# A change to a kernel

A Trainium2 kernel in raw Bass. Each change is traced through the code before it is run; then its result is given, and at the end why.

## The inputs

From the reference program:

~~~python
D_MODEL = 1024
BATCH = 1
SEQ = 256
DEPTH = 1
DEC_BATCH = 1
DEC_SEQ = 1024
PAST_LEN = 512
GRID_W = 64
HEAD_DIM = 64
ATTN_SCALE = HEAD_DIM ** -0.5
EPS = 1e-6
NA_HEADS = 8
NA_WIDTH = NA_HEADS * HEAD_DIM
NA_KH = 8
NA_KW = 16
NA_QCB = 16
NA_KCB = 32
NA_NCB = GRID_W // NA_QCB
WA_Q_HEADS = 8
WA_KV_HEADS = 2
WA_GROUP = WA_Q_HEADS // WA_KV_HEADS
WA_WIDTH = WA_Q_HEADS * HEAD_DIM
WA_KV_WIDTH = WA_KV_HEADS * HEAD_DIM
WINDOW = 128
WA_BLOCK = 128
ROPE_HALF = HEAD_DIM // 2
ROPE_BASE = 10000.0
IN_SPLITS = (NA_WIDTH, NA_WIDTH, NA_WIDTH, NA_WIDTH,
             WA_WIDTH, WA_KV_WIDTH, WA_KV_WIDTH, WA_WIDTH,
             D_MODEL, D_MODEL)
D_IN = 4 * NA_WIDTH + 2 * WA_WIDTH + 2 * WA_KV_WIDTH + 2 * D_MODEL
kernel_name = "hybrid_natten_swa_diffusion_step"
_drawn_inputs = setup_inputs
def setup_inputs(seed: int = 0) -> dict:
    key = jax.random.key(seed)
    ks = jax.random.split(key, 20)
    f32 = jnp.float32
    nrm = lambda k, shp, s: jax.random.normal(k, shp, f32) * s
    return {
        "x_prompt": nrm(ks[0], (BATCH, SEQ, D_MODEL), 1.0),
        "x_sample": nrm(ks[1], (DEC_BATCH, DEC_SEQ, D_MODEL), 1.0),
        "cache_a_k": nrm(ks[2], (DEC_BATCH, DEPTH, PAST_LEN, NA_HEADS, HEAD_DIM), 1.0),
        "cache_a_v": nrm(ks[3], (DEC_BATCH, DEPTH, PAST_LEN, NA_HEADS, HEAD_DIM), 1.0),
        "cache_b_k": nrm(ks[4], (DEC_BATCH, DEPTH, PAST_LEN, WA_KV_HEADS, HEAD_DIM), 1.0),
        "cache_b_v": nrm(ks[5], (DEC_BATCH, DEPTH, PAST_LEN, WA_KV_HEADS, HEAD_DIM), 1.0),
        "c": nrm(ks[6], (DEC_BATCH, D_MODEL), 1.0),
        "c_ctx": nrm(ks[7], (D_MODEL,), 1.0),
        "w_ada": nrm(ks[8], (DEPTH, D_MODEL, 3 * D_MODEL), D_MODEL ** -0.5),
        "b_ada": nrm(ks[9], (DEPTH, 3 * D_MODEL), 0.02),
        "w_in": nrm(ks[10], (DEPTH, D_MODEL, D_IN), D_MODEL ** -0.5),
        "rpb_a": nrm(ks[11], (DEPTH, NA_HEADS, 2 * NA_KH - 1, 2 * NA_KW - 1), 0.1),
        "sink_b": nrm(ks[12], (DEPTH, WA_Q_HEADS), 0.5),
        "w_br_a": nrm(ks[13], (DEPTH, NA_WIDTH, D_MODEL), NA_WIDTH ** -0.5),
        "w_br_b": nrm(ks[14], (DEPTH, WA_WIDTH, D_MODEL), WA_WIDTH ** -0.5),
        "w_out": nrm(ks[15], (DEPTH, D_MODEL, D_MODEL), D_MODEL ** -0.5),
        "final_norm_g": 1.0 + nrm(ks[16], (D_MODEL,), 0.02),
    }
def setup_inputs(seed=0):
    import zlib
    import numpy as np
    out = dict(_drawn_inputs(seed))
    spreads = {}
    factors = {'cache_a_k': 3.364,
     'cache_a_v': 3.015,
     'cache_b_k': 3.808,
     'cache_b_v': 3.406,
     'rpb_a': 64.0,
     'sink_b': 28.856,
     'final_norm_g': 8.197}
    for name, (base, spread) in spreads.items():
        noise = np.random.default_rng([zlib.crc32(name.encode()), seed]).standard_normal(out[name].shape)
        drawn = base * np.exp(spread * noise) if base else spread * noise
        out[name] = __import__('jax').numpy.asarray(drawn.astype(out[name].dtype))
    for name, factor in factors.items():
        out[name] = (out[name] * factor).astype(out[name].dtype)
    return out
~~~

## The kernel

This version passes the check below. Parts that the changes do not touch are left out, as marked.

~~~python
from contextlib import ExitStack
import numpy as np
import concourse.bass as bass
from concourse import mybir
F32 = mybir.dt.float32
F32R = mybir.dt.float32r
ALU = mybir.AluOpType
ACT = mybir.ActivationFunctionType
AX = mybir.AxisListType
P = 128
D = 1024
KD = D // P
LAT, PROMPT = 1024, 256
TOK = LAT + PROMPT
PAST = 512
HD = 64
# ... lines 17 to 30 left out
PAIRS = 4
# ... lines 32 to 38 left out
UNITS = [(0, 0, 512), (0, 512, 384), (0, 896, 384), (1, 0, 384), (1, 384, 384), (1, 768, 512),
         (2, 0, 384), (2, 384, 384), (2, 768, 256), (2, 1024, 256)]
NU = len(UNITS)
ENDS = [3, 6, 10]
STEPS = 9
SAMPLES = STEPS - 1
CHUNKS = [2] + [4] * SAMPLES
CHUNK0 = [sum(CHUNKS[:s]) for s in range(STEPS)]
NCHUNK = sum(CHUNKS)
def split_mm(eng, out, lhs, rhs, n_k):
    for k in range(n_k):
        for i, (a, b) in enumerate(((0, 0), (0, 1), (1, 0))):
            mm = eng.matmul(out, lhs(a, k), rhs(b, k), start=(k == 0 and i == 0), stop=(k == n_k - 1 and i == 2))
    return mm
def front(nc, io, block, left, right, right_later, ident, scol, hm, wv, wkb, wt, wraw, craw, w_in, w_hi, w_lo):
# ... lines 54 to 97 left out
    def ring_wait(eng, n):
        eng.wait_ge(ring_in[n % RING], 16 * (n // RING + 1))
# ... lines 100 to 110 left out
    def _(sp):
# ... lines 112 to 115 left out
        def load_ada(half, k):
# ... lines 117 to 119 left out
            elif n >= SCALE and n - RING == KEYS:
                sp.wait_ge(wk_lo, 1)
            elif n >= SCALE:
# ... lines 123 to 138 left out
        def load_tile(n):
            src = (io["w_gate"][0], io["w_q"][0], io["w_ka"][0])[n]
            if n > 0:
                sp.wait_ge(w_lo, n)
            sp.dma_start(wraw[:, :], src).then_inc(w_in, 16)
        def store_v(u):
# ... lines 145 to 154 left out
            sp.dma_start(io["v_d"][t * P:(t + 1) * P, n * 2 * HW:(n + 1) * 2 * HW],
# ... lines 156 to 188 left out
        load_tile(0)
# ... lines 190 to 193 left out
        load_tile(1)
        store_v(GATE_AT + 6)
        store_v(GATE_AT + 7)
        load_tile(2)
        for u in range(16, 2 * TT):
            store_v(u)
            if u == 17:
# ... lines 201 to 203 left out
                for part in range(2):
                    for kv in range(2):
                        sp.dma_start(io["kb_d"][kv, part], kst[kv * HD:(kv + 1) * HD, part, :].bitcast(F32)
# ... lines 207 to 217 left out
    def _(pe):
# ... lines 219 to 243 left out
        def keys_chunk(g, k):
            t0, n = tokens(g)
            pe.wait_ge(lo_done, g * KD + k + 1)
            for i, (a, b) in enumerate(((0, 0), (0, 1), (1, 0))):
# ... lines 248 to 409 left out
    def _(dve):
        def normalise(g):
            t0, n = XG[g]
            dve.wait_ge(rms_done, g + 1)
            dve.reciprocal(rstd[:, t0:t0 + n], rms[:, t0:t0 + n]).then_inc(rstd_done, 1)
            dve.wait_ge(rstd_done, g + 1)
            for t in range(n):
                dve.tensor_scalar(x(g)[:, t, :], x(g)[:, t, :], rstd[:, t0 + t:t0 + t + 1], None, ALU.mult
                                  ).then_inc(xn_done, 1)
# ... lines 419 to 473 left out
        normalise(0)
# ... lines 475 to 494 left out
        normalise(1)
# ... lines 496 to 504 left out
        normalise(2)
# ... lines 506 to 523 left out
def pairs(nc, io, block, hm, ident, wt, wraw, craw, w_in, w_hi, w_lo, tiles, own, counts, earlier_stage, branch, f=None):
    A = branch == "a"
# ... lines 526 to 539 left out
    PROJ = 2 if A else 1
    TILES = PROJ + GPP
    SLOT = [0, 1, 2, 0, 1] if A else [0, 2, 1, 2]
    BEFORE = 3 if A else 3 + 5 * PAIRS
# ... lines 544 to 550 left out
    NG = PROJ * 3
# ... lines 552 to 557 left out
    PROMPT_AT = 5 if A else 1
# ... lines 559 to 564 left out
    (craw_in, c_split, ckh, cvh, s_done, m2_done, m_done, exp_done, r_done, p_done, t_done, hi_done, lo_done, pva_done,
     pvb_done, ot_done, o_done, d_done, g_done) = (counts[n] for n in COUNTS)
    g_out = [counts["g_out0"], counts["g_out1"]]
    proj_done, xa, xd, x_used = sem("proj_done"), sem("xa"), sem("xd"), sem("x_used")
    vw_in, m1_done, o_out = sem("vw_in"), sem("m1_done"), sem("o_out")
# ... lines 570 to 574 left out
    else:
        const_in, band_in, kk_in, m3_done, esk_done, den_done = (
            sem(n) for n in ("const_in", "band_in", "kk_in", "m3_done", "esk_done", "den_done"))
        r_raw, r_swp, r_cos, r_sin, r_rot, nsk_done = (
            sem(n) for n in ("r_raw", "r_swp", "r_cos", "r_sin", "r_rot", "nsk_done"))
        o_out_a, ko_out_a = earlier_stage
    sink_in = counts["sink_in"]
    base = 0 if A else PAIRS
# ... lines 583 to 602 left out
    def chunk_blocks(s):
        if s == 0 and A:
            return [[(2 * h + kb, t) for kb in range(2) for t in range(2)] for h in range(2)]
        if s == 0:
            return [[(2 * h + kb, t) for h in range(2) for t in range(2)] for kb in range(2)]
        if A:
            near = [(4, 0), (5, 0), (4, 1), (6, 0), (5, 1), (6, 1)]
        else:
            near = [(kb, t) for kb in (4, 5, 6) for t in (0, 1)]
# ... lines 612 to 621 stand in the diff
            sp.dma_start(sink[:, :], io["sink"].to_broadcast([P, 8])).then_inc(sink_in, 16)
        else:
            sp.wait_ge(m_done, 2 * STEPS * PAIRS)
            sp.dma_start(cos[:, :], io["cos"]).then_inc(const_in, 16)
            sp.dma_start(sin[:, :], io["sin"]).then_inc(const_in, 16)
        def body(p, last):
            pb = p + base
            def load_tile(n):
                i, ahead, _ = SPLITS[n]
                q = p + ahead
                if last and ahead:
                    src = io["w_br"][n // 2]
                elif i >= PROJ:
                    src = io["w_gate"][(q + base) * GPP + (i - PROJ)]
                elif i == 1:
                    src = io["w_ka"][q]
                else:
                    src = io["w_q"][q + base]
                sp.wait_ge(w_lo, p * TILES + BEFORE + n)
                sp.dma_start(wraw[:, :], src).then_inc(w_in, 16)
            def load_caches():
                for slot in range(2):
                    sp.wait_ge(g_out[slot], pb * (NU // 2) * 16)
                sp.dma_start(craw[:, 0:PAST], io["ck" + branch][p]).then_inc(craw_in, 16)
                sp.dma_start(craw[:, PAST:PAST + 4 * CH * HD], io["cv" + branch][p]).then_inc(craw_in, 16)
            def load_bias(n):
# ... lines 648 to 669 stand in the diff
                        sp.dma_start(vw[:, rg * NCB + j, :].bitcast(F32),
                                     v[4 * rg:4 * rg + 4, KC0[j]:KC0[j] + KC, bass.ds(p * 256, 256)]
                                     ).then_inc(vw_in, 16)
# ... lines 673 to 686 stand in the diff
            if A:
                for n in range(3, 6):
                    load_bias(n)
            load_tile(3)
            if A:
                load_tile(4)
        turns(sp, body)
    @block.gpsimd
    def _(pool):
# ... lines 696 to 704 left out
        with pool.Fori(0, PAIRS) as p:
# ... lines 706 to 720 left out
    def _(pe):
        def body(p, last):
            pb = p + base
            pe.wait_ge(exp_done, pb * 2 * STEPS)
            def project(n):
# ... lines 726 to 730 left out
                if earlier:
                    pe.wait_ge(x_used, p * NG + earlier[-1] + 1)
# ... lines 733 to 735 left out
            def unit(u):
# ... lines 737 to 742 left out
                pe.wait_ge(g_done, pb * NU + u)
                mm = split_mm(pe, d_ps[:, 0:n], lambda a, k: tile(i, a, k), lambda b, k: hm[:, b, k, t0:t0 + n], KD)
                mm.then_inc(d_done, 1)
            def score(s, t, out, rhs, head=None):
                if s == 0:
                    h, q0 = head, LAT + t * P
                elif A:
# ... lines 750 to 752 left out
                cols = lambda ap: ap[..., q0:q0 + P]
                pe.matmul(out, cols(q1[:, h, :]), rhs(h, slice(0, P)), start=True, stop=False)
                return pe.matmul(out, cols(q2[:, h, :]), rhs(h, slice(0, P)), start=False, stop=True)
            def scores(s):
                if s == 0:
                    if A:
# ... lines 759 to 769 stand in the diff
                        for head in range(2):
                            mm = score(s, t, prompt_scores(t, head), lambda h, r: kk[r, h, LAT:TOK], head)
                        continue
                    score(s, t, s_ps[:, 2 * t + s % 2, :], lambda h, r: kc[r, h, :])
                    if A:
                        j = (s - 1) % 4
# ... lines 776 to 780 left out
                mm.then_inc(s_done, 1)
            def transposes(s, c):
                n = CHUNK0[s] + c
                if c == 0:
                    pe.wait_ge(p_done, pb * 2 * STEPS + 2 * s + 2)
                if n >= 2:
                    pe.wait_ge(lo_done, pb * NCHUNK + n - 1)
                for b, (kb, t) in enumerate(chunk_blocks(s)[c]):
                    mm = pe.transpose(t_ps[:, n % 2, b * P:(b + 1) * P], probs_block(s, t, kb), ident[:, :])
# ... lines 790 to 802 stand in the diff
                    work = [(vp[:, kb, 0:P], 4 * kb, 0, 4) for kb in range(2)]
                elif half == 0:
                    h = (s - 1) // 4 if A else 0
                    work = [(vc[:, kb, h, :], 2 * kb, 0, 2) for kb in range(4)]
                elif A:
                    h, j = (s - 1) // 4, (s - 1) % 4
# ... lines 809 to 813 left out
                for n, (v, b0, c0, nb) in enumerate(work):
# ... lines 815 to 820 left out
                mm.then_inc(pvb_done if half else pva_done, 1)
            for n in range(NG):
# ... lines 823 to 844 left out
        turns(pe, body)
    @block.scalar
    def _(act):
        if A:
            for done, count in stored:
                act.wait_ge(done, count)
            act.dma_start(rowm[:, :, :], io["rowmask"]).then_inc(const_in, 16)
            act.dma_start(colm[:, :, :], io["colmask"]).then_inc(const_in, 16)
        else:
            act.dma_start(band[:, :, :], io["band"]).then_inc(band_in, 16)
# ... lines 855 to 861 stand in the diff
                                   scale=QSCALE if A else 1.0).then_inc(ckh, 1)
            def split_values():
                act.activation(vc[:, :, :, 0:HD],
                               craw[:, PAST:PAST + 4 * CH * HD].rearrange("p (b h c) -> p b h c", h=CH, c=HD),
                               ACT.Copy).then_inc(cvh, 1)
            def projected(n):
# ... lines 868 to 870 left out
                act.wait_ge(proj_done, p * NG + n + 1)
# ... lines 872 to 875 left out
                elif A:
                    act.activation(kk[0:HD, 0, tok], bank[0:HD, :], ACT.Copy, scale=QSCALE).then_inc(xa, 1)
                else:
                    if g == 2:
                        act.wait_ge(x_used, p * NG)
                    else:
                        act.wait_ge(r_swp, p * 2 + g)
                    act.activation((rot if g == 2 else raw)[:, 0:tn], bank, ACT.Copy, scale=QSCALE).then_inc(r_raw, 1)
                    if n == PROMPT_AT:
                        exps(0)
                    if g == 2:
                        act.wait_ge(r_raw, p * 3 + n + 1)
# ... lines 888 to 892 left out
            def high(s, chunks):
                for c in chunks:
# ... lines 895 to 899 left out
                    if c == 2:
                        act.wait_ge(pvb_done, pb * SAMPLES + s - 1)
                    act.activation(pt[:, 0, c * 512:c * 512 + cols], t_ps[:, n % 2, 0:cols], ACT.Copy
                                   ).then_inc(hi_done, 1)
            def exps(s):
                for t in range(2):
# ... lines 906 to 910 left out
                    if s == 0:
                        for h in range(2):
# ... lines 913 to 915 left out
                            if h == 1:
                                ex.then_inc(exp_done, 1)
# ... lines 918 to 923 left out
                    act.activation(probs_run(s, t), scores_run(s, t), ACT.Exp, bias=mx[:, t:t + 1], scale=-1.0,
                                   accum_out=den[:, t:t + 1]).then_inc(exp_done, 1)
                    if not A:
                        act.activation(esk[:, t:t + 1], nsk[:, t:t + 1], ACT.Exp, bias=mx[:, t:t + 1], scale=-1.0
                                       ).then_inc(esk_done, 1)
            def gate_out(u):
                b, t0, n = UNITS[u]
                act.wait_ge(g_done, pb * NU + u + 1)
                act.dma_start(io["gates_d"][pb * GPP + b, :, t0:t0 + n], gst[:, u % 2, 0:n]).then_inc(g_out[u % 2], 16)
            def gate(u):
# ... lines 934 to 940 stand in the diff
                i = SPLITS[n][0] if not (last and n == 3) else 2
                act.wait_ge(w_in, (p * TILES + BEFORE + n + 1) * 16)
                if A:
                    sem, value = [(proj_done, p * NG + 3), (proj_done, p * NG + 6), (d_done, pb * NU + ENDS[0]),
                                  (d_done, pb * NU + ENDS[1]), (d_done, pb * NU + ENDS[2])][n]
                else:
                    sem, value = [(d_done, pb * NU), (proj_done, p * NG + 3), (d_done, pb * NU + ENDS[0]),
                                  (d_done, pb * NU + ENDS[1 if last else 2])][n]
                act.wait_ge(sem, value)
                act.activation(wt[:, SLOT[i], 0, :], wraw[:, :], ACT.Copy).then_inc(w_hi, 1)
            def tile_highs(s):
                for n, (_, _, at) in enumerate(SPLITS):
                    if (LAST_AT if last and n == 3 else at) == s:
                        tile_high(n)
            def low_half(s):
                if s == 0:
                    act.wait_ge(pva_done, pb * STEPS + 1)
                else:
                    act.wait_ge(pvb_done, pb * SAMPLES + s)
                act.wait_ge(o_done, pb * STEPS + s)
                cols = 4 * P if s == 0 else 2 * P
                if A and s == 0:
# ... lines 963 to 976 stand in the diff
                act.dma_start(io["new_ak"][p], kout[:, :]).then_inc(ko_out, 16)
            for s in range(STEPS + 1):
                if s == STEPS:
                    gate(s)
                elif s >= 2:
                    low_half(s - 2)
                if s > 0:
# ... lines 984 to 992 stand in the diff
                    low_half(s - 2)
                if s > 0:
                    high(s - 1, range(2, CHUNKS[s - 1]))
                gate_out(s)
                if s < STEPS:
                    tile_highs(s)
# ... lines 999 to 1018 stand in the diff
        turns(act, body)
    @block.vector
    def _(dve):
        if A:
            for done, count in stored:
                dve.wait_ge(done, count)
        else:
            dve.wait_ge(sink_in, 16)
            dve.tensor_scalar(nsink[:, :], sink[:, :], -1.0, None, ALU.mult).then_inc(nsk_done, 1)
            dve.wait_ge(nsk_done, 1)
        def body(p, last):
            pb = p + base
            if not A:
                dve.tensor_copy(nsk[:, :], nsink[:, bass.ds(p * 2, 2)]).then_inc(nsk_done, 1)
# ... lines 1033 to 1044 stand in the diff
            def projected(n):
                _, g, bank = PROJECTED[n]
                t0, tn = GROUPS[g]
                tok, bank = slice(t0, t0 + tn), s_ps[:, bank, 0:tn]
                if A:
                    dve.wait_ge(proj_done, p * NG + n + 1)
                if A and n < 3:
# ... lines 1052 to 1058 left out
                    dve.tensor_tensor(tiled(q2[HD:P, 1, tok]), rows(bank[HD:P, :]), tiled(q1[HD:P, 1, tok]).bitcast(F32),
                                      ALU.subtract).then_inc(x_used, 1)
                elif A:
# ... lines 1062 to 1067 left out
                    for h in range(2):
                        r = slice(h * HD, (h + 1) * HD)
                        last = dve.scalar_tensor_tensor(
                            out=kk[(1 - h) * HD:(2 - h) * HD, h, tok], in0=bank[r, :], scalar=QSCALE,
                            in1=kk[r, h, tok].bitcast(F32), op0=ALU.mult, op1=ALU.subtract)
                    last.then_inc(x_used, 1)
                else:
                    dve.wait_ge(r_raw, p * 3 + n + 1)
                    if g < 2:
                        dve.wait_ge(const_in, 32)
                        dve.wait_ge(x_used, p * NG + n)
# ... lines 1079 to 1090 left out
                    for h in range(2):
                        r = slice(h * HD, (h + 1) * HD)
                        last = dve.tensor_tensor(q2[r, h, tok], rot[r, 0:tn], q1[r, h, tok].bitcast(F32), ALU.subtract)
                    last.then_inc(x_used, 1)
# ... lines 1095 to 1101 left out
            def minima(s):
                dve.wait_ge(s_done, pb * STEPS + s + 1)
# ... lines 1104 to 1116 left out
                dve.wait_ge(m1_done, p * SAMPLES + s if A else p * STEPS + s + 1)
                dve.wait_ge(m2_done, pb * SAMPLES + s)
# ... lines 1119 to 1122 left out
                dve.wait_ge(m3_done, p * SAMPLES + s)
                dve.tensor_tensor(mx[:, 0:2], nm[:, 0:2], nsk[:, :], ALU.min).then_inc(m_done, 2)
            def prompt_minima():
                dve.wait_ge(s_done, pb * STEPS + 1)
                if not A:
                    dve.wait_ge(r_raw, p * 3 + 2)
# ... lines 1129 to 1138 left out
            def normalise(s):
                dve.wait_ge(exp_done, pb * 2 * STEPS + 2 * s + 2)
                if s > 0:
                    dve.wait_ge(p_done, pb * 2 * STEPS + 2 * s)
                n = 4 if s == 0 else 2
                if A:
                    dve.reciprocal(rden[:, 0:n], den[:, 0:n]).then_inc(r_done, 1)
                else:
                    dve.wait_ge(esk_done, p * 2 * STEPS + 2 * s + 2)
                    dve.tensor_tensor(den2[:, 0:n], den[:, 0:n], esk[:, 0:n], ALU.add).then_inc(den_done, 1)
                    dve.wait_ge(den_done, p * STEPS + s + 1)
                    dve.reciprocal(rden[:, 0:n], den2[:, 0:n]).then_inc(r_done, 1)
                dve.wait_ge(r_done, pb * STEPS + s + 1)
                for t in range(2):
                    if s == 0:
                        for h in range(2):
                            c = 2 * t + h
                            scaled = dve.tensor_scalar(prompt_probs(t, h), prompt_probs(t, h), rden[:, c:c + 1], None,
                                                       ALU.mult)
                        scaled.then_inc(p_done, 1)
                        continue
                    dve.tensor_scalar(probs_run(s, t), probs_run(s, t), rden[:, t:t + 1], None, ALU.mult
                                      ).then_inc(p_done, 1)
            def tile_low(n):
                i = SPLITS[n][0] if not (last and n == 3) else 2
# ... lines 1164 to 1166 left out
            def tile_lows(s):
                for n, (_, _, at) in enumerate(SPLITS):
                    if (LAST_AT if last and n == 3 else at) == s:
                        tile_low(n)
            def add_halves(s):
                dve.wait_ge(ot_done, pb * STEPS + s + 1)
                if s == 0:
                    if not A:
                        dve.wait_ge(o_out_a, PAIRS * 16)
                    dve.wait_ge(o_out, p * (O_STORES * 16))
                if s == 0:
                    for h in range(2):
                        c = slice(2 * h * P, 2 * (h + 1) * P)
                        last = dve.tensor_tensor(ost[HD * h:HD * h + HD, LAT:TOK], o_ps[0:HD, c], otmp[0:HD, c], ALU.add)
                    last.then_inc(o_done, 1)
                elif A:
                    h, j = (s - 1) // 4, (s - 1) % 4
                    dst = grid(ost[HD * h:HD * h + HD, :], 0, ROWS, QC * j, QC)
                    dve.tensor_tensor(dst, o_ps[0:HD, 0:2 * P].rearrange("p (r c) -> p r c", c=QC),
                                      otmp[0:HD, 0:2 * P].rearrange("p (r c) -> p r c", c=QC), ALU.add).then_inc(o_done, 1)
                else:
                    for t in range(2):
                        last = dve.tensor_tensor(ost[HD * t:HD * t + HD, (s - 1) * P:s * P],
# ... lines 1190 to 1204 stand in the diff
                    minima(s)
                if 2 <= s < STEPS:
                    add_halves(s - 2)
                if s > 0:
                    low(s - 1, range(min(2, CHUNKS[s - 1])))
                if s == STEPS:
# ... lines 1211 to 1229 stand in the diff
    return o_out, (ko_out if A else x_used)
CT = 256
PIECES = 4
GSLOTS = 4
CHUNKS_ = TOK // CT
WT = 2 * KD
# ... lines 1236 to 1239 left out
def wait_split(eng, f, m):
    if m >= 2:
        eng.wait_ge(f["w_lo"], m - 1)
def tile_high_f(act, f, m):
    act.wait_ge(f["w_in"][(m - 2) % 4], ((m - 2) // 4 + 1) * 16)
    act.activation(weight(f, m, 0), weight_raw(f, m), ACT.Copy).then_inc(f["w_hi"], 1)
def tile_low_f(dve, f, m):
# ... lines 1247 to 1252 stand in the diff
def first_gated(dve, f, n):
    oz0, og = f["oz0"], f["og"]
    dve.wait_ge(f["silu_done"], n + 1)
    dve.tensor_tensor(oz0[:, n, 1, :, :], oz0[:, n, 1, :, :], oz0[:, n, 0, :, :], ALU.mult).then_inc(f["og_prod"], 1)
    dve.wait_ge(f["og_prod"], n + 1)
    dve.tensor_copy(og[:, n, 0, :, :], oz0[:, n, 1, :, :]).then_inc(f["og_hi"], 1)
    dve.wait_ge(f["og_hi"], n + 1)
    dve.tensor_tensor(og[:, n, 1, :, :], oz0[:, n, 1, :, :], og[:, n, 0, :, :].bitcast(F32), ALU.subtract
                      ).then_inc(f["og_lo"], 1)
def finish_tables(nc, own):
# ... lines 1263 to 1266 left out
    f["first_in"] = [sem(f"first_in{n}") for n in range(PIECES)]
# ... lines 1268 to 1270 left out
def finish(nc, io, block, f, counts, w_lo, o_out_a, ko_out, o_out, x_used):
    def sem(name):
        return nc.alloc_semaphore(name=f"{name}_f")
    og, oz, oz0, gt, tp, mg, x, y, gate, gain = (
        f[n] for n in ("og", "oz", "oz0", "gt", "tp", "mg", "x", "y", "gate", "gain"))
# ... lines 1276 to 1279 left out
    s_done, m_done, exp_done, c_split, lo_done, o_done, g_done, pvb_done = (
        counts[n] for n in ("s_done", "m_done", "exp_done", "c_split", "lo_done", "o_done", "g_done", "pvb_done"))
    g_out = [counts["g_out0"], counts["g_out1"]]
    oz_in = f["first_in"][0:2]
# ... lines 1284 to 1290 left out
    ALL = 2 * PAIRS
    HALF = NU // 2
    EXTRA = [[4], [5, 6], [7], [8, 9], [10], [11, 12], [13], [14, 15]]
    def turns(eng, body):
        body(0, True, False)
        with eng.Fori(1, CHUNKS_ - 1) as i:
            body(i, False, False)
        body(CHUNKS_ - 1, False, True)
    @block.sync
    def _(sp):
# ... lines 1301 to 1305 left out
        def load_oz(i, n):
            tok = bass.ds(i * CT, CT)
            srcs = [io[d][2 * n:2 * n + 2, :, tok].rearrange("b p t -> p b t") for d in ("o_d", "gates_d")]
            if not (isinstance(i, int) and i == 1 and n < 2):
                sp.wait_ge(og_lo, i * PIECES + n - 1)
            for which in range(2):
                sp.dma_start(oz[:, n % 2, which, :, :], srcs[which]).then_inc(oz_in[n % 2], 16)
        def load_gt(i, j):
            src = io["gates_d"][8:24, :, bass.ds(i * CT, CT)].rearrange("(w j) p t -> j p w t", w=2)[j]
# ... lines 1315 to 1331 stand in the diff
        sp.wait_ge(w_lo, TILES_TOTAL)
        load_w(4)
        sp.wait_ge(m_done, ALL * 2 * STEPS)
        sp.wait_ge(g_out[0], (ALL - 1) * HALF * 16)
        sp.wait_ge(g_out[1], (ALL - 1) * HALF * 16)
        load_gt(0, 0)
        load_gt(0, 1)
        sp.wait_ge(g_out[0], ALL * HALF * 16)
        sp.wait_ge(g_out[1], ALL * HALF * 16)
        load_w(5)
        sp.wait_ge(pvb_done, ALL * SAMPLES)
# ... lines 1343 to 1345 left out
        sp.wait_ge(o_out, PAIRS * 32 + 16)
        def body(i, first, last):
            for j in range(GSLOTS, KD):
                if first:
                    load_w(2 * j - 1)
                    load_w(2 * j)
                load_gt(i, j)
            if first:
                load_w(WT - 1)
                sp.dma_start(gain[:, :], io["gain"].to_broadcast([P, D])).then_inc(gain_in, 16)
            if not last:
                load_oz(i + 1, 0)
                load_oz(i + 1, 1)
            for e in range(2):
                src = io["x"][bass.ds(i * CT + e * P, P), :]
                if first:
                    wait_split(sp, f, WT - 2 + e)
                else:
                    sp.wait_ge(sq_done, i * 2 + e - 1)
                sp.dma_start(x[:, e, :], src).then_inc(x_in[e], 16)
            stream = io["gate_d"][bass.ds(i // (LAT // CT), 1), :].to_broadcast([P, D])
            if not first:
                sp.wait_ge(gated, i * 4)
            sp.dma_start(gate[:, :], stream).then_inc(gate_in, 16)
            if not last:
                load_oz(i + 1, 2)
                load_oz(i + 1, 3)
                for j in range(GSLOTS):
                    load_gt(i + 1, j)
            for e in range(2):
                dst = io["y"][bass.ds(i * CT + e * P, P), :]
                sp.wait_ge(y_done, i * 2 + e + 1)
                sp.dma_start(dst, y[:, e, :]).then_inc(y_out[e], 16)
        turns(sp, body)
        sp.wait_ge(ko_out, PAIRS * 16)
# ... lines 1381 to 1383 left out
    def _(act):
        def silu(i, n):
            act.wait_ge(oz_in[n % 2], ((i - 1) * (PIECES // 2) + n // 2 + 2) * 32)
# ... lines 1387 to 1398 left out
        def body(i, first, last):
            sigmoid(i, 0)
            sigmoid(i, 1)
            if not first:
                for e in range(2):
                    root(i - 1, e)
            for j in range(KD):
                if 0 < j < KD - 1:
                    sigmoid(i, j + 1)
                if first:
                    for m in EXTRA[j]:
                        tile_high_f(act, f, m)
                act.wait_ge(summed, i * KD + j + 1)
                act.activation(mg[:, 0, j, :], tp[:, j % 2, 0, :], ACT.Copy).then_inc(mg_hi, 1)
            if not last:
                for n in range(PIECES):
                    silu(i + 1, n)
            if last:
                for e in range(2):
                    root(i, e)
        turns(act, body)
    @block.gpsimd
    def _(pool):
        def og_low(i, n):
            pool.wait_ge(og_hi, i * PIECES + n + 1)
# ... lines 1424 to 1426 left out
        def body(i, first, last):
            for j in range(KD):
                pool.wait_ge(b_prod, (i * KD + j) * 2 + 2)
                pool.tensor_tensor(tp[:, j % 2, 0, :], tp[:, j % 2, 0, :], tp[:, j % 2, 1, :], ALU.add
                                   ).then_inc(summed, 1)
                pool.wait_ge(mg_hi, i * KD + j + 1)
                pool.tensor_tensor(mg[:, 1, j, :], tp[:, j % 2, 0, :], mg[:, 0, j, :].bitcast(F32), ALU.subtract
                                   ).then_inc(mg_lo, 1)
            if not last:
                for n in range(PIECES):
                    og_low(i + 1, n)
        turns(pool, body)
    @block.tensor
    def _(pe):
        pe.wait_ge(exp_done, ALL * 2 * STEPS)
        def body(i, first, last):
            def branch(j, br):
# ... lines 1444 to 1447 left out
                if j == 0:
                    pe.wait_ge(og_lo, i * PIECES + 2 * br + 2)
                if not (first and j < 2):
                    pe.wait_ge(b_prod, 2 * (i * KD + j - 2) + br + 1)
                split_mm(pe, b_ps[:, j % 2, br, 0:CT],
# ... lines 1453 to 1463 left out
            if first:
                pe.wait_ge(lo_done, ALL * NCHUNK)
                pe.wait_ge(o_done, ALL * STEPS)
                pe.wait_ge(g_done, ALL * NU)
            def output(e, n, k):
                for q, (a, b) in enumerate(((0, 0), (0, 1), (1, 0))):
# ... lines 1470 to 1488 left out
        turns(pe, body)
    @block.vector
    def _(dve):
        def gate_o(i, n):
            dve.wait_ge(silu_done, i * PIECES + n + 1)
            dve.tensor_tensor(oz[:, n % 2, 0, :, :], oz[:, n % 2, 0, :, :], oz[:, n % 2, 1, :, :], ALU.mult
                              ).then_inc(og_prod, 1)
            dve.wait_ge(og_prod, i * PIECES + n + 1)
# ... lines 1497 to 1506 left out
        def body(i, first, last):
            for j in range(KD):
                dve.wait_ge(sig_done, i * KD + j + 1)
                if not (first and j < 2):
                    dve.wait_ge(mg_lo, i * KD + j - 1)
                for br in range(2):
                    dve.wait_ge(b_done[br], i * KD + j + 1)
                    dve.tensor_tensor(tp[:, j % 2, br, :], b_ps[:, j % 2, br, 0:CT], gt[(j + 2) % GSLOTS][:, br, :], ALU.mult
                                      ).then_inc(b_prod, 1)
                if j == 1 and not first:
                    for e in range(2):
                        scaled(i - 1, e)
                if first:
                    for m in EXTRA[j]:
                        tile_low_f(dve, f, m)
            if not last:
                for n in range(PIECES):
                    gate_o(i + 1, n)
            if first:
                dve.wait_ge(gain_in, 16)
            dve.wait_ge(gate_in, (i + 1) * 16)
            for e in range(2):
                dve.wait_ge(x_in[e], (i + 1) * 16)
                if not first:
                    dve.wait_ge(y_out[e], i * 16)
                for n in range(2):
                    half = slice(n * 512, (n + 1) * 512)
                    dve.wait_ge(y_mm, i * 4 + 2 * e + n + 1)
                    dve.tensor_tensor(y[:, e, half], y_ps[:, e, half], gate[:, half], ALU.mult).then_inc(gated, 1)
                    dve.wait_ge(gated, i * 4 + 2 * e + n + 1)
                    dve.tensor_tensor(y[:, e, half], y[:, e, half], x[:, e, half], ALU.add).then_inc(res, 1)
                if last:
                    scaled(i, e)
        turns(dve, body)
COUNTS = ("craw_in", "c_split", "ckh", "cvh", "s_done", "m2_done", "m_done", "exp_done", "r_done", "p_done", "t_done",
          "hi_done", "lo_done", "pva_done", "pvb_done", "ot_done", "o_done", "d_done", "g_done")
TILES_TOTAL = 3 + 5 * PAIRS + 4 * PAIRS
GAP0, GAP1, GAP2 = 128, 512, 344
def build(nc, io):
    w_in, w_hi, w_lo = (nc.alloc_semaphore(name=n) for n in ("w_in", "w_hi", "w_lo"))
# ... lines 1547 to 1594 left out
    with ExitStack() as ctx:
# ... lines 1596 to 1603 left out
        own_f["mg"] = sb(ctx, "mg", [P, 2, KD, CT], F32R)
        own_f["tp"] = sb(ctx, "tp", [P, 2, 2, CT])
        own_f["oz"] = sb(ctx, "oz", [P, 2, 2, 2, CT])
        own_f["gt"] = [sb(ctx, f"gt{n}", [P, 2, CT]) for n in range(GSLOTS)]
        with ExitStack() as early:
            own_f["oz0"] = sb(early, "oz0", [P, PIECES, 2, 2, CT])
        own_f["og"] = sb(ctx, "og", [P, PIECES, 2, 2, CT], F32R)
# ... lines 1611 to 1614 left out
        own_f.update({n: tiles["norm_f"][:, 2 * i:2 * i + 2] for i, n in enumerate(("ss", "rms", "rstd", "epsc"))})
    counts = {n: nc.alloc_semaphore(name=n + "_pairs") for n in COUNTS + ("g_out0", "g_out1", "sink_in")}
    f = finish_tables(nc, own_f)
    with nc.Block() as block:
        stored, v_lo = front(nc, io, block, left, right, later, ident, small["scol"], hm, wv, wkb, wt, wraw, craw,
                             w_in, w_hi, w_lo)
        o_out_a, ko_out = pairs(nc, io, block, hm, ident, wt, wraw, craw, w_in, w_hi, w_lo, tiles, own_a, counts,
                                (stored, v_lo), "a")
        o_out, x_used = pairs(nc, io, block, hm, ident, wt, wraw, craw, w_in, w_hi, w_lo, tiles, own_b, counts,
                              (o_out_a, ko_out), "b", f)
        finish(nc, io, block, f, counts, w_lo, o_out_a, ko_out, o_out, x_used)
def constants():
# ... lines 1627 to 1634 left out
    for ty, j in enumerate(TYPE_BLOCK):
# ... lines 1636 to 1652 left out
def layout(x_prompt, x_sample, cache_a_k, cache_a_v, cache_b_k, cache_b_v, c, c_ctx, w_ada, b_ada, w_in, rpb_a,
# ... lines 1654 to 1670 left out
    a["cka"] = f(cache_a_k)[0, 0].transpose(1, 2, 0).reshape(PAIRS, P, PAST)
    a["cva"] = f(cache_a_v)[0, 0].reshape(4, P, PAIRS, P).transpose(2, 1, 0, 3).reshape(PAIRS, P, 4 * P)
    kb = f(cache_b_k)[0, 0].transpose(1, 2, 0)
    a["ckb"] = np.stack([np.concatenate([kb[p // 2]] * 2) for p in range(PAIRS)])
    vb = f(cache_b_v)[0, 0].reshape(4, P, 2, HD).transpose(2, 1, 0, 3).reshape(2, P, 4 * HD)
    a["cvb"] = np.stack([vb[p // 2] for p in range(PAIRS)])
# ... lines 1677 to 1684 left out
SCRATCH = {"v_d": [TOK, VH * 2 * HD], "kb_d": [2, 2, HD, TOK], "gates_d": [GATE_BLOCKS, P, TOK],
           "o_d": [KD, P, TOK], "gate_d": [2, D]}
OUTS = {"y": [TOK, D], "new_ak": [PAIRS, P, PROMPT], "new_av": [PROMPT, 8 * HD], "new_bk": [P, PROMPT],
# ... lines 1688 to 1693 left out
    io = {}
# ... lines 1695 to 1697 left out
        io[name] = nc.dram_tensor(name, shape, F32, kind="Internal").ap()
    for name, shape in OUTS.items():
        io[name] = nc.dram_tensor(name, shape, F32, kind="ExternalOutput").ap()
# ... lines 1701 to 1707 left out
~~~

## The check

Each version is built for the chip and then run in the instruction-level simulator with its race detector on. The run must end, and the outputs must be finite and agree with the reference within bounds. A version can fail by a data race, a semaphore race, a deadlock, NaN or inf, wrong values, a read of memory that it has not written, or a refusal by the build. The simulator fills memory that was never written with NaN and refuses most reads of bytes that still belong to an earlier tile. The race detector takes semaphore waits and drains, with what follows from them, as order. Queue order serves between TensorE's matmuls and transposes, except in the row-tile case below; on another engine it does not order a compute instruction's write after an earlier compute instruction's read, whatever the distance. It also counts as data races, when nothing orders them, two engines on one PSUM bank and 32-partition quadrant, reads included; two matmuls from different row tiles of one tiling mode into one bank and quadrant; and two Pool instructions in which different Q7 cores both read or both write the same 16 partitions, the cores being counted from each operand's start partition. A wait on an engine's compute instruction covers its earlier compute instructions. Most reads of SBUF or PSUM bytes last written under another tensor's name are refused, padding included.

## Change 1, to the kernel above

~~~diff
--- before.py
+++ after.py
@@ -612,10 +612,16 @@
         ctx_ = [(kb, t) for kb in range(4) for t in (0, 1)]
         return [ctx_[0:4], ctx_[4:8], near[0:4], near[4:6]]
     def turns(eng, body):
-        with eng.Fori(0, PAIRS if A else PAIRS - 1) as p:
-            body(p, False)
-        if not A:
-            body(PAIRS - 1, True)
+        if A:
+            with eng.Fori(0, PAIRS) as p:
+                body(p, False)
+        else:
+            for p in range(PAIRS):
+                body(p, p == PAIRS - 1)
+    def fresh(p):
+        return A or p % 2 == 0
+    def loads(p):
+        return p if A else PAIRS + p // 2
     @block.sync
     def _(sp):
         if A:
@@ -648,22 +654,23 @@
                 sp.wait_ge(m_done, pb * 2 * STEPS + COMB_FREE[n])
                 sp.dma_start(comb[:, n % 2, :, :], io["bias"][p * 2 + n // 3, n % 3].rearrange("t p c -> p t c")
                              ).then_inc(comb_in[n % 2], 16)
-            if A:
-                load_caches()
-                load_tile(0)
-            else:
-                kv = p // 2
-                sp.wait_ge(exp_done, pb * 2 * STEPS)
+            kv = 0 if A else p // 2
+            if not A and fresh(p):
+                sp.wait_ge(s_done, pb * STEPS)
                 for h in range(2):
                     for part in range(2):
                         r0 = HD * ((h + part) % 2)
                         sp.dma_start(kk[r0:r0 + HD, h, :].bitcast(F32), io["kb_d"][kv, part]).then_inc(kk_in, 16)
+            if fresh(p):
                 load_caches()
-                load_tile(0)
-            sp.wait_ge(pvb_done, pb * SAMPLES)
+            load_tile(0)
             if A:
                 for done, count in stored:
                     sp.wait_ge(done, count)
+                load_bias(0)
+                load_bias(1)
+            sp.wait_ge(pvb_done, pb * SAMPLES)
+            if A:
                 for rg in range(4):
                     for j in range(NCB):
                         v = io["v_d"][0:LAT, :].rearrange("(r c) n -> r c n", c=GRID_W)
@@ -673,14 +680,17 @@
                 sp.dma_start(vp[:, :, :].bitcast(F32),
                              io["v_d"][LAT:TOK, bass.ds(p * 256, 256)].rearrange("(t p) n -> p t n", p=P)
                              ).then_inc(vw_in, 16)
-            else:
-                v = io["v_d"][:, bass.ds(kv * 128 + 1024, 128)]
+            elif fresh(p):
+                v = io["v_d"][:, kv * 128 + 1024:(kv + 1) * 128 + 1024]
                 sp.dma_start(vw[:, :, :].bitcast(F32), v[0:LAT, :].rearrange("(t p) n -> p t n", p=P)).then_inc(vw_in, 16)
                 sp.dma_start(vp[:, :, :].bitcast(F32), v[LAT:TOK, :].rearrange("(t p) n -> p t n", p=P)).then_inc(vw_in, 16)
-            if A:
-                load_bias(0)
-                load_bias(1)
             load_tile(1)
+            if last:
+                sp.wait_ge(x_used, p * NG + NG)
+                sp.wait_ge(o_out_a, PAIRS * 16)
+                sp.wait_ge(o_out, p * 32)
+                for n in range(3):
+                    load_first(sp, f, io, n)
             if A:
                 load_bias(2)
             load_tile(2)
@@ -759,11 +769,15 @@
                         pe.wait_ge(q2_zero, 2)
                     pe.wait_ge(x_used, p * NG + PROMPT_READY)
                     if not A:
-                        pe.wait_ge(kk_in, (p + 1) * 64)
+                        pe.wait_ge(kk_in, (p // 2 + 1) * 64)
                 else:
                     if s == 1:
+                        pe.wait_ge(x_used, p * NG + (NG if A else 2))
+                        pe.wait_ge(c_split, loads(p) * 3 + 2)
+                    if s == 1 and not A:
+                        pe.wait_ge(r_raw, p * NG + NG)
+                    if s == 5 and not A:
                         pe.wait_ge(x_used, p * NG + NG)
-                        pe.wait_ge(c_split, pb * 3 + 2)
                     pe.wait_ge(exp_done, pb * 2 * STEPS + 2 * s)
                 for t in range(2):
                     if s == 0:
@@ -790,13 +804,13 @@
                 mm.then_inc(t_done, 1)
             def weighted(s, half):
                 if s == 0:
-                    pe.wait_ge(vw_in, (p + 1) * 16 * (17 if A else 2))
+                    pe.wait_ge(vw_in, (p + 1) * 16 * 17 if A else (p // 2 + 1) * 32)
                 last_chunk = CHUNKS[s] if half else 2
                 pe.wait_ge(lo_done, pb * NCHUNK + CHUNK0[s] + last_chunk)
                 if half == 0:
                     pe.wait_ge(o_done, pb * STEPS + s)
                 if half == 0 and s == 1:
-                    pe.wait_ge(c_split, pb * 3 + 3)
+                    pe.wait_ge(c_split, loads(p) * 3 + 3)
                 if s == 0 and A:
                     work = [(vp[:, kb, h * P:(h + 1) * P], 4 * h + 2 * kb, 2 * h, 2) for h in range(2) for kb in range(2)]
                 elif s == 0:
@@ -855,7 +869,7 @@
         def body(p, last):
             pb = p + base
             def split_keys():
-                act.wait_ge(craw_in, (pb + 1) * 32)
+                act.wait_ge(craw_in, (loads(p) + 1) * 32)
                 for h in range(2):
                     r0 = HD * h
                     act.activation(kc[r0:r0 + HD, h, :], craw[r0:r0 + HD, 0:PAST], ACT.Copy,
@@ -934,7 +948,7 @@
                 n = UNITS[u][2]
                 act.wait_ge(d_done, pb * NU + u + 1)
                 if u < 2:
-                    act.wait_ge(c_split, pb * 3 + 2 + u)
+                    act.wait_ge(c_split, loads(p) * 3 + 2 + u)
                 act.wait_ge(g_out[u % 2], (pb * (NU // 2) + u // 2) * 16)
                 act.activation(gst[:, u % 2, 0:n], d_ps[:, 0:n], ACT.Copy).then_inc(g_done, 1)
             def tile_high(n):
@@ -963,14 +977,14 @@
                     act.wait_ge(ko_out, (p + 1) * 16)
                 act.activation(otmp[0:HD, 0:cols], o_ps[HD:P, 0:cols], ACT.Copy).then_inc(ot_done, 1)
             for n in range(NG):
-                if n == 1:
+                if n == 1 and fresh(p):
                     split_keys()
                 if n == 1 and A:
                     split_values()
                 if A and n == PROMPT_AT:
                     exps(0)
                 projected(n)
-            if not A:
+            if not A and fresh(p):
                 split_values()
             if A:
                 act.wait_ge(ko_done, p + 1)
@@ -984,9 +998,6 @@
                     high(s - 1, range(min(2, CHUNKS[s - 1])))
                 if 0 < s < STEPS:
                     exps(s)
-                if last and s == STEPS - 1:
-                    first_silu(act, f, 0)
-                    first_silu(act, f, 1)
                 if s < STEPS:
                     gate(s)
                 if s == STEPS:
@@ -999,20 +1010,22 @@
                 if last and s == 5:
                     act.wait_ge(o_done, pb * STEPS + 3)
                     act.dma_start(io["o_d"][pb, :, 0:2 * P], ost[:, 0:2 * P]).then_inc(o_out, 16)
+                if last and s == 3:
+                    for n in range(3):
+                        first_silu(act, f, n)
             if last:
-                first_silu(act, f, 2)
                 first_silu(act, f, 3)
             if not last:
                 tile_highs(STEPS)
-            if last:
-                act.wait_ge(d_done, (pb + 1) * NU)
-                tile_high_f(act, f, 2)
-                tile_high_f(act, f, 3)
             if not A:
                 act.wait_ge(o_done, pb * STEPS + STEPS - 1)
                 t0 = 2 * P if last else 0
                 act.dma_start(io["o_d"][pb, :, t0:LAT - P], ost[:, t0:LAT - P]).then_inc(o_out, 16)
             low_half(STEPS - 1)
+            if last:
+                act.wait_ge(d_done, (pb + 1) * NU)
+                tile_high_f(act, f, 2)
+                tile_high_f(act, f, 3)
             act.wait_ge(o_done, (pb + 1) * STEPS)
             t0 = 0 if A else LAT - P
             act.dma_start(io["o_d"][pb, :, t0:TOK], ost[:, t0:TOK]).then_inc(o_out, 16)
@@ -1033,12 +1046,12 @@
             def split_keys():
                 for h in range(2):
                     r0, r1 = HD * h, HD * (1 - h)
-                    dve.wait_ge(ckh, pb * 2 + h + 1)
+                    dve.wait_ge(ckh, loads(p) * 2 + h + 1)
                     dve.scalar_tensor_tensor(out=kc[r1:r1 + HD, h, :], in0=craw[r0:r0 + HD, 0:PAST],
                                              scalar=QSCALE if A else 1.0, in1=kc[r0:r0 + HD, h, :].bitcast(F32),
                                              op0=ALU.mult, op1=ALU.subtract).then_inc(c_split, 1)
             def split_values():
-                dve.wait_ge(cvh, pb + 1)
+                dve.wait_ge(cvh, loads(p) + 1)
                 dve.tensor_tensor(vc[:, :, :, HD:],
                                   craw[:, PAST:PAST + 4 * CH * HD].rearrange("p (b h c) -> p b h c", h=CH, c=HD),
                                   vc[:, :, :, 0:HD].bitcast(F32), ALU.subtract).then_inc(c_split, 1)
@@ -1190,15 +1203,16 @@
                                                  o_ps[0:HD, t * P:(t + 1) * P], otmp[0:HD, t * P:(t + 1) * P], ALU.add)
                     last.then_inc(o_done, 1)
             for n in range(NG):
-                if n == 1:
+                if n == 1 and fresh(p):
                     split_keys()
                 if n == 1 and A:
                     split_values()
                 if n == PROMPT_AT:
                     prompt_minima()
                 projected(n)
-            normalise(0)
-            if not A:
+                if n == PROMPT_AT:
+                    normalise(0)
+            if not A and fresh(p):
                 split_values()
             for s in range(STEPS + 1):
                 if 0 < s < STEPS:
@@ -1211,19 +1225,17 @@
                     add_halves(s - 2)
                 if 0 < s < STEPS:
                     normalise(s)
-                if last and s == STEPS - 1:
-                    first_gated(dve, f, 0)
                 if s > 0:
                     low(s - 1, range(2, CHUNKS[s - 1]))
-                if last and s == STEPS - 1:
-                    first_gated(dve, f, 1)
                 if s < STEPS:
                     tile_lows(s)
+                if last and 3 <= s < 6:
+                    first_gated(dve, f, s - 3)
             if last:
-                for n in range(2, 4):
-                    first_gated(dve, f, n)
+                first_gated(dve, f, 3)
+            add_halves(STEPS - 1)
+            if last:
                 tile_low_f(dve, f, 2)
-            add_halves(STEPS - 1)
             if not last:
                 tile_lows(STEPS)
         turns(dve, body)
@@ -1247,6 +1259,10 @@
     dve.wait_ge(f["w_hi"], m - 1)
     dve.tensor_tensor(weight(f, m, 1), weight_raw(f, m), weight(f, m, 0).bitcast(F32), ALU.subtract
                       ).then_inc(f["w_lo"], 1)
+def load_first(sp, f, io, n):
+    for which, d in enumerate(("gates_d", "o_d")):
+        sp.dma_start(f["oz0"][:, n, which, :, :], io[d][2 * n:2 * n + 2, :, 0:CT].rearrange("b p t -> p b t")
+                     ).then_inc(f["first_in"][n], 16)
 def first_silu(act, f, n):
     act.wait_ge(f["first_in"][n], 32)
     act.activation(f["oz0"][:, n, 0, :, :], f["oz0"][:, n, 0, :, :], ACT.Silu).then_inc(f["silu_done"], 1)
@@ -1315,17 +1331,8 @@
             if not (isinstance(i, int) and i == 0 and j < GSLOTS):
                 sp.wait_ge(b_prod, i * 2 * KD + 2 * (j - GSLOTS + 1))
             sp.dma_start(gt[(j + 2) % GSLOTS][:, :, :], src).then_inc(gt_in[j % GSLOTS], 16)
-        sp.wait_ge(o_out_a, PAIRS * 16)
-        sp.wait_ge(g_out[0], PAIRS * HALF * 16)
-        sp.wait_ge(g_out[1], PAIRS * HALF * 16)
-        sp.wait_ge(x_used, PAIRS * 3)
-        for n in range(PIECES):
-            if n == 2:
-                sp.wait_ge(o_out, (PAIRS - 1) * 32 + 16)
-            sp.dma_start(oz0[:, n, 0, :, :], io["gates_d"][2 * n:2 * n + 2, :, 0:CT].rearrange("b p t -> p b t")
-                         ).then_inc(f["first_in"][n], 16)
-            sp.dma_start(oz0[:, n, 1, :, :], io["o_d"][2 * n:2 * n + 2, :, 0:CT].rearrange("b p t -> p b t")
-                         ).then_inc(f["first_in"][n], 16)
+        sp.wait_ge(o_out, (PAIRS - 1) * 32 + 16)
+        load_first(sp, f, io, 3)
         sp.wait_ge(s_done, ALL * STEPS)
         load_w(2)
         load_w(3)
~~~

### Trace

1. Hunks in order.
- `turns`: stage B becomes a Python loop; `fresh` and `loads` are new.
- sp loads: B fetches kk, caches, vw and vp only at p = 0 and 2. The kk guard moves from exp_done to s_done. A's `load_bias(0/1)` move ahead of the pvb_done wait. On the last pair sp issues `load_first` 0..2.
- PE: kk_in, vw_in and c_split targets change; B's s=1 waits x_used +2 and r_raw +3, and s=5 waits x_used +3.
- ACT: craw_in and c_split targets; conditional splits; silus 0..2 at s=3, silu 3 after the loop; `tile_high_f` after `low_half(8)`.
- DVE: ckh and cvh targets; `normalise(0)` right after `projected(PROMPT_AT)`; gated pieces at s=3..5; `tile_low_f(2)` after `add_halves(8)`.
- `load_first` is factored out; finish loads piece 3 only.

2. Counts of the shared semaphores. A adds 3 c_split, 2 ckh, 1 cvh and 32 craw_in per pair, so 12, 8, 4 and 128 at its end. B p=0: loads=4, so craw_in 160, ckh 9 and 10, cvh 5, c_split 14 and 15. p=1: loads=4, the same targets, already met, and no split runs. p=2: loads=5, craw_in 192, ckh 11/12, cvh 6, c_split 17/18. p=3 repeats them. All agree with what is incremented. `fresh` with A short-circuits before a register is tested.

3. Stage-local counts. kk_in gains 4 x 16 = 64 at p=0 and p=2; waits are 64, 64, 128, 128. vw_in gains 32 at p=0 and p=2; waits are 32, 32, 64, 64. The v slice at kv=1 is columns 1152:1280, within the 1280 that the A form plus two kv heads give.

4. Can kk be overwritten while read? At p=2 sp waits s_done >= 54, which needs every score of p=1; PE is kk's reader in B. At p=0 the target is 36. A's s=8 scores waited for exp_done past s=7, and ACT reached those exps after `ko_done`; A's kk writes precede x_used, which PE's s=1 waited for. Ordered in both cases.

5. kc and vc at p=2: ACT's `split_keys` comes after its own exps(8) of p=1, behind s_done through the minima. `split_values` follows `low_half(8)`, which waited pvb_done. DVE's halves wait ckh and cvh. For p=1 and 3, kc and vc keep pair data of the same kv head, which is right because `ckb` and `cvb` are built from p // 2.

6. gst and craw: load_caches waits g_out, so they look shared. At p=2 the target is 6*5*16 = 480 on both slots, all earlier gate stores. At p=1 gate(0) waits c_split 14, satisfied, and g_out 400. Nothing loads craw then, so nothing is lost.

7. PE starting s=1 in B before the third projection is consumed. The order of PROJECTED is left out, but `r_swp, p*2+g` and the g==2 wait `x_used, p*NG` fit prompt first, then g=0, then g=1. s=1..4 read tokens below 512, finished by x_used p*3+2; s=5 reads token 512 and waits +3. Is a projection bank still being read when s_ps is rewritten? Its B reader is ACT's Copy, which increments r_raw; PE waits r_raw p*3+3. DVE takes no proj_done wait in B and waits r_raw instead. Then exp_done +2 covers prompt scores. Banks are free.

8. Could exps(1) now overwrite something DVE's projected(2) uses? exps follow m_done of minima(1), which sits after projected(2) on DVE. Still ordered.

9. `normalise(0)` before projected(2): it needs exp_done +2 and esk +2. ACT runs exps(0) inside projected(1), needing prompt_minima, which DVE runs before projected(1). No cycle. rden: the previous tensor_scalar reads are covered by p_done, which PE's transposes, hi_done and DVE's low steps carried back. In A PROMPT_AT=5 is the last n, so the order is unchanged.

10. A's bias move: `load_bias` keeps its own m_done guard and comes after the `stored` waits. COMB_FREE is left out. An m_done target of an earlier pair cannot depend on vw loads issued later in this one. No new cycle shows.

11. Early `load_first`, last pair, p=3. sp waits x_used 12, o_out_a 64 and o_out 96. o_d blocks 0..5 are A's four and B's p=0,1: complete. gates_d rows 0..7 belong to A; the dropped 320 waits are covered by the 480 wait at p=2 on the same sp sequencer. Can o_out 96 be met by a last-pair store? ACT's first such store waits o_done after add_halves(0), which itself waited o_out 96. No.

12. Piece 3: finish waits 3*32+16 = 112. The second store of the last pair could fill that count, but ACT issues it after first_silu(3), which needs first_in[3], loaded after the 112 wait. So the order stands.

13. oz0's bytes. The guard for stage B's rope buffers is x_used 12, kept; DVE's later increment covers its earlier reads of raw, cos and sin. The loads used to follow load_tile(3) (w_lo 38) and now follow load_tile(1) (w_lo 36). Whether oz0 also overlaps something live past x_used is in left-out allocation lines; the printed code guards it only with x_used. og follows oz0's early stack; first_gated consumes oz0[n,0] before writing og[n,0], and the in-place pattern is unchanged.

14. Deadlock at s=3? load_tile(1) needs w_lo 36, the low split of tile 0. Its position is left out, but the tile order fits slot 1, needed by unit 3, whose gate(3) ACT passes before the silus. sp then issues load_first without waiting for ACT. DVE's gated(0) waits silu 1, at the end of ACT's s=3, whose needs DVE has already met. Pieces 1 and 2 follow.

15. Tail: ACT does silu 3, store 2, low_half(8), high splits 2 and 3, then waits o_done. DVE does gated 3, add_halves(8) on ot_done, then tile_low_f(2). Both sides moved together. load_first(3) needs w_lo 38, inside the loop, and store 1 from s=5. No loop. ost: store 2 reads 256:896, add_halves(8) writes 896:1024, disjoint.

16. Weighing: counts, order and cycles all close on the printed lines. The riskiest new access is the early DMA into oz0, closed by `sp.wait_ge(x_used, p * NG + NG)`; a residual doubt is the unseen layout. The forecast is a pass.

Verdict before the run: it passes the check (chance of passing: 79 in 100).

### Result

The version passed the check. It also gave the right result on a Trainium2 chip.

## Why change 1 passed

A near version deadlocked:

~~~text
DeadlockException: Deadlock detected!
simulate(): machine quiescent with 40 timeline(s) still parked — deadlock:
  core 0 I-3850: parked on SemWait { wait: SyncWait { sync_type: semaphore, id: 102, ant_name: Some("w_lo"), wait_mode: sem_ge_imm, wait_value: Some(38), wait_reg: None }, receive_overhead_ns: 0 }
  core 0 I-6360: parked on SemWait { wait: SyncWait { sync_type: semaphore, id: 115, ant_name: Some("lo_done_pairs"), wait_mode: sem_ge_imm, wait_value: Some(249), wait_reg: None }, receive_overhead_ns: 29 }
[cut]
~~~

From that version to this one:

~~~diff
--- before.py
+++ after.py
@@ -686,4 +686,10 @@
                 sp.dma_start(vp[:, :, :].bitcast(F32), v[LAT:TOK, :].rearrange("(t p) n -> p t n", p=P)).then_inc(vw_in, 16)
             load_tile(1)
+            if last:
+                sp.wait_ge(x_used, p * NG + NG)
+                sp.wait_ge(o_out_a, PAIRS * 16)
+                sp.wait_ge(o_out, p * 32)
+                for n in range(3):
+                    load_first(sp, f, io, n)
             if A:
                 load_bias(2)
@@ -1254,4 +1260,8 @@
     dve.tensor_tensor(weight(f, m, 1), weight_raw(f, m), weight(f, m, 0).bitcast(F32), ALU.subtract
                       ).then_inc(f["w_lo"], 1)
+def load_first(sp, f, io, n):
+    for which, d in enumerate(("gates_d", "o_d")):
+        sp.dma_start(f["oz0"][:, n, which, :, :], io[d][2 * n:2 * n + 2, :, 0:CT].rearrange("b p t -> p b t")
+                     ).then_inc(f["first_in"][n], 16)
 def first_silu(act, f, n):
     act.wait_ge(f["first_in"][n], 32)
@@ -1322,15 +1332,6 @@
                 sp.wait_ge(b_prod, i * 2 * KD + 2 * (j - GSLOTS + 1))
             sp.dma_start(gt[(j + 2) % GSLOTS][:, :, :], src).then_inc(gt_in[j % GSLOTS], 16)
-        sp.wait_ge(o_out_a, PAIRS * 16)
-        sp.wait_ge(g_out[0], PAIRS * HALF * 16)
-        sp.wait_ge(g_out[1], PAIRS * HALF * 16)
-        sp.wait_ge(x_used, PAIRS * 3)
-        for n in range(PIECES):
-            if n >= 2:
-                sp.wait_ge(o_out, (PAIRS - 1) * 32 + 16 * (n - 2))
-            sp.dma_start(oz0[:, n, 0, :, :], io["gates_d"][2 * n:2 * n + 2, :, 0:CT].rearrange("b p t -> p b t")
-                         ).then_inc(f["first_in"][n], 16)
-            sp.dma_start(oz0[:, n, 1, :, :], io["o_d"][2 * n:2 * n + 2, :, 0:CT].rearrange("b p t -> p b t")
-                         ).then_inc(f["first_in"][n], 16)
+        sp.wait_ge(o_out, (PAIRS - 1) * 32 + 16)
+        load_first(sp, f, io, 3)
         sp.wait_ge(s_done, ALL * STEPS)
         load_w(2)
~~~

The change moves `first_silu` 0..2 to ACT's `s == 3` in the last pair, so pieces 0..2 of `oz0` must be loaded by then. The line that keeps this right is the `if last:` block directly after `load_tile(1)`, where sp calls `load_first` for `n in range(3)`.

The near version had those loads in `finish`, behind `load_tile(2)` and `load_tile(3)` on sp's in-order stream. At p = 3 `load_tile(3)` waits for 3*4 + 23 + 3 = 38, which is the message's `w_lo` value. Count 38 needs tile 2's high and low splits. ACT stands in `first_silu(act, f, 0)` waiting for `first_in[0]`, which sp would feed only later. Tile 2's place in `SPLITS` is not printed; the stall shows it likely falls after that point.

The other parked wait fits: `lo_done_pairs` 249 = 7*34 + 11, the `transposes` wait `pb * NCHUNK + n - 1` at n = 12, step 3 chunk 2. Its low half comes from DVE's next trip, which likely never starts, because `first_gated(dve, f, 0)` needs the silu.

The deciding rule comes from the code: each engine's stream stops at an unmet wait, so the producer of `first_in` must precede any sp wait that depends on ACT passing the silu. In the passing order sp needs `w_lo` only up to 36 before those loads; its other waits there do not depend on ACT passing the silu.

The trace in hindsight. The forecast was right. Step 14 decided it: `load_first` 0..2 needs w_lo only up to 36 on sp before it, so ACT's silus at s=3 are fed. One phrase there is false: "sp then issues load_first without waiting for ACT". Its waits for x_used 12 and o_out 96 do depend on ACT's projection copies and ACT's stores, all issued before that silu. The other recounted values stand, among them 36, 54, 480, 400, 320, 96 and 112.

Step 14 inferred tile 0's place from left-out `SPLITS`. Steps 7, 10, 11 and 13 leaned on unseen `PROJECTED`, `COMB_FREE`, `O_STORES` and the layout around `oz0`. The pass settles the doubt about `oz0`'s overlap for the simulator, and the chip gave the right result.

To carry over. When a consumer is moved earlier on one engine, check that its DMA is issued before every wait on the issuing queue that depends on the consumer's engine getting past it, counting those wait values for the last trip.
